# A change to a kernel

A Trainium2 kernel in raw Bass. Each change is traced through the code before it is run; then its result is given, and at the end why.

## The inputs

From the reference program:

~~~python
D_MODEL = 1024
BATCH = 1
SEQ = 512
DEPTH = 2
N_MEM = 256
N_MIXERS = 2
N_GLA = (DEPTH + 1) // 2
N_CONV = DEPTH // 2
GLA_HEADS = 4
GLA_DK = 128
GLA_DV = 256
GLA_QK = GLA_HEADS * GLA_DK
GLA_V = GLA_HEADS * GLA_DV
GLA_GATE_RANK = 16
GLA_GATE_NORM = 16.0
GLA_CHUNK = 64
CONV_CH = D_MODEL
CONV_WIDTH = 31
MEM_HEADS = 4
MEM_DH = 128
MEM_W = MEM_HEADS * MEM_DH
D_FF = 2816
ALPHA = (2 * DEPTH) ** 0.25
BETA = (8 * DEPTH) ** -0.25
LN_EPS = 1e-5
RMS_EPS = 1e-6
GLA_IN = 2 * GLA_QK + 2 * GLA_V + GLA_GATE_RANK + MEM_W
GLA_OUT_IN = GLA_V + MEM_W
CONV_IN = 2 * CONV_CH + MEM_W
CONV_OUT_IN = CONV_CH + MEM_W
kernel_name = "hybrid_gla_conformer_deepnorm_memory"
_drawn_inputs = setup_inputs
def setup_inputs(seed: int = 0) -> dict:
    key = jax.random.key(seed)
    ks = jax.random.split(key, 20)
    nrm = lambda k, shape, s: jax.random.normal(k, shape, jnp.float32) * s
    return {
        "x": nrm(ks[0], (BATCH, SEQ, D_MODEL), 1.0),
        "mem": nrm(ks[1], (BATCH, N_MEM, D_MODEL), 1.0),
        "ln_g": 1.0 + nrm(ks[2], (DEPTH, 3, D_MODEL), 0.01),
        "ln_b": nrm(ks[3], (DEPTH, 3, D_MODEL), 0.01),
        "ffn1_w_gu": nrm(ks[4], (DEPTH, D_MODEL, 2 * D_FF), D_MODEL ** -0.5),
        "ffn1_w_down": nrm(ks[5], (DEPTH, D_FF, D_MODEL), BETA * D_FF ** -0.5),
        "ffn2_w_gu": nrm(ks[6], (DEPTH, D_MODEL, 2 * D_FF), D_MODEL ** -0.5),
        "ffn2_w_down": nrm(ks[7], (DEPTH, D_FF, D_MODEL), BETA * D_FF ** -0.5),
        "mem_w_kv": nrm(ks[8], (DEPTH, D_MODEL, 2 * MEM_W), D_MODEL ** -0.5),
        "gla_w_in": nrm(ks[9], (N_GLA, D_MODEL, GLA_IN), D_MODEL ** -0.5),
        "gla_w_gate2": nrm(ks[10], (N_GLA, GLA_GATE_RANK, GLA_QK), GLA_GATE_RANK ** -0.5),
        "gla_b_gate": nrm(ks[11], (N_GLA, GLA_QK), 0.01),
        "gla_g_onorm": 1.0 + nrm(ks[12], (N_GLA, GLA_DV), 0.01),
        "gla_w_out": nrm(ks[13], (N_GLA, GLA_OUT_IN, D_MODEL), BETA * GLA_OUT_IN ** -0.5),
        "conv_w_in": nrm(ks[14], (N_CONV, D_MODEL, CONV_IN), D_MODEL ** -0.5),
        "conv_w_dw": nrm(ks[15], (N_CONV, CONV_WIDTH, CONV_CH), CONV_WIDTH ** -0.5),
        "conv_b_dw": nrm(ks[16], (N_CONV, CONV_CH), 0.01),
        "conv_ln_g": 1.0 + nrm(ks[17], (N_CONV, CONV_CH), 0.01),
        "conv_ln_b": nrm(ks[18], (N_CONV, CONV_CH), 0.01),
        "conv_w_out": nrm(ks[19], (N_CONV, CONV_OUT_IN, D_MODEL), BETA * CONV_OUT_IN ** -0.5),
    }
def setup_inputs(seed=0):
    import zlib
    import numpy as np
    out = dict(_drawn_inputs(seed))
    spreads = {}
    factors = {'gla_w_gate2': 3.108,
     'gla_b_gate': 24.252,
     'gla_g_onorm': 55.629,
     'conv_b_dw': 8.0,
     'conv_ln_g': 53.668,
     'conv_ln_b': 54.165,
     'mem': 3.328,
     'mem_w_kv': 3.24}
    for name, (base, spread) in spreads.items():
        noise = np.random.default_rng([zlib.crc32(name.encode()), seed]).standard_normal(out[name].shape)
        drawn = base * np.exp(spread * noise) if base else spread * noise
        out[name] = __import__('jax').numpy.asarray(drawn.astype(out[name].dtype))
    for name, factor in factors.items():
        out[name] = (out[name] * factor).astype(out[name].dtype)
    return out
~~~

## The kernel

This version passes the check below. Parts that the changes do not touch are left out, as marked.

~~~python
from contextlib import ExitStack
import concourse.bass as bass
from concourse import mybir
ALU = mybir.AluOpType
ACT = mybir.ActivationFunctionType
F32 = mybir.dt.float32
F32R = mybir.dt.float32r
I32 = mybir.dt.int32
AX_X = mybir.AxisListType.X
P = 128
SEQ = 512
D = 1024
# ... lines 13 to 16 left out
FF = 2816
FK = FF // P
HEADS = 4
# ... lines 20 to 22 left out
RANK = 16
# ... lines 24 to 29 left out
GATE_NORM = 16.0
# ... lines 31 to 35 left out
ROW_BDW = 2 * ROW_B
ROW_CG, ROW_CB = ROW_BDW + DK, ROW_BDW + 2 * DK
ROW_GATE = ROW_BDW + 3 * DK
ROW_ONORM = ROW_GATE + HEADS
ROWS = ROW_ONORM + 2
KV_N = 0
N_FFN = FK + 16
FFN_N = [8, 70, 108, 168]
GLA_N, GLA_OUT_N = 46, 62
# ... lines 45 to 51 left out
LN_FFN = [0, 2, 3, 6]
# ... lines 53 to 63 left out
DOWN_BANKS = [(6, 7), (0, 1), (2, 3), ((0, 1), (2, 3))]
# ... lines 65 to 68 left out
def x_base(ln, h=1):
# ... lines 70 to 76 left out
def build(nc, a, out):
    kv_dram = nc.dram_tensor("kv_scratch", (DEPTH, P, 2048), F32, kind="Internal").ap()
    with ExitStack() as ctx:
        def sem(name):
            return ctx.enter_context(nc.semaphore(name))
# ... lines 82 to 92 left out
        prm = sb("prm", [P, ROWS])
# ... lines 94 to 99 left out
        xhi = sb("xhi", [P, DK, SEQ], F32R)
        xlo = sb("xlo", [P, DK, SEQ], F32R)
        u = sb("u", [P, DK, SEQ])
        raw = sb("raw", [P, 2, 8, 256])
        whi = sb("whi", [P, 2, 8, 256], F32R)
        wlo = sb("wlo", [P, 2, 8, 256], F32R)
        scratch = sb("scratch", [P, 9, SEQ])
        usum, qsum, shift, delta, rstd = (scratch[:, i, :] for i in range(5))
        sq = [scratch[:, 5, :], scratch[:, 6, :]]
        act_out = [scratch[:, 7, :], scratch[:, 8, :]]
# ... lines 110 to 118 left out
        h_hi, h_lo = views(("h_hi", [P, FK, SEQ], F32R), ("h_lo", [P, FK, SEQ], F32R))
        qkv, mo_hi_g, mo_lo_g, qm_g, bk, ke, v_tok = views(
            ("qkv", [P, 16, SEQ], F32), ("mo_hi_g", [P, HEADS, SEQ], F32R), ("mo_lo_g", [P, HEADS, SEQ], F32R),
            ("qm_g", [P, HEADS, SEQ], F32), ("bk", [P, HEADS, SEQ], F32), ("ke", [P, HEADS, SEQ], F32),
# ... lines 123 to 127 left out
            ("y_lo", [P, 8, SEQ], F32R), ("y_hi", [P, 8, SEQ], F32R))
        conv_in, _, qm_c, mo_hi_c, mo_lo_c, kv_c, pp_c, c_lo, cin_hi, cin_lo = views(
            ("conv_in", [P, DK, PAD + SEQ], F32), ("align_c", [P, SEQ - DK * PAD % SEQ], F32), ("qm_c", [P, HEADS, SEQ], F32),
            ("mo_hi_c", [P, HEADS, SEQ], F32R), ("mo_lo_c", [P, HEADS, SEQ], F32R),
            ("kv_c", [P, 2048], F32), ("pp_c", [P, 2048], F32), ("c_lo", [P, DK, SEQ], F32R),
# ... lines 133 to 144 stand in the diff
        qm_of = [qm_g, qm_c]
        mo_hi_of, mo_lo_of = [mo_hi_g, mo_hi_c], [mo_lo_g, mo_lo_c]
        bank = [ctx.enter_context(nc.psum_tensor(f"bank{i}", [P, SEQ], F32)) for i in range(8)]
        spare_hi, spare_lo = xhi[:, :, HALF:SEQ], xlo[:, :, HALF:SEQ]
        def mean_at(ln):
            return bank[6][:, :] if HALVED[ln] == DK else bank[5][:, HALF:SEQ]
        rows_loaded, mem_loaded, x_loaded, consts, gate_w_loaded = (
            sem(n) for n in ("rows_loaded", "mem_loaded", "x_loaded", "consts", "gate_w_loaded"))
        raw_loaded = [sem("raw_loaded0"), sem("raw_loaded1")]
        hi_ready, lo_ready, w_used = sem("hi_ready"), sem("lo_ready"), sem("w_used")
        tr_done, tr_evac = sem("tr_done"), sem("tr_evac")
        mem_hi_ready, mem_ready = sem("mem_hi_ready"), sem("mem_ready")
        kv_evac, kvv_done, kvv_evac, kv_stored, kv_loaded = (
            sem(n) for n in ("kv_evac", "kvv_done", "kvv_evac", "kv_stored", "kv_loaded"))
        silu_done, mul_done, h_hi_done, h_done = (
            sem(n) for n in ("silu_done", "mul_done", "h_hi_done", "h_done"))
        y_even, y_evac, res_done, u0_ready, u_acc, q_acc, sq_done = (
            sem(n) for n in ("y_even", "y_evac", "res_done", "u0_ready", "u_acc", "q_acc", "sq_done"))
        shift_mm, shift_ready, stats_mm, stat_step, var_ready, rs_ready, rstd_diag, mean_mm, rstd_mm = (
            sem(n) for n in ("shift_mm", "shift_ready", "stats_mm", "stat_step", "var_ready",
                             "rs_ready", "rstd_diag", "mean_mm", "rstd_mm"))
# ... lines 166 to 173 stand in the diff
                             "pt_mm", "pt_evac", "mo_mm", "mo_hi_done", "mo_done"))
        kdt_mm, kdt_evac, att_mm, att_evac, ds_mm, state_done, o_mm, o_read, ss_done = (
            sem(n) for n in ("kdt_mm", "kdt_evac", "att_mm", "att_evac", "ds_mm", "state_done",
                             "o_mm", "o_read", "ss_done"))
        reset_done, att_clear = sem("reset_done"), sem("att_clear")
        rms_mm, rms_var, rms_rs, rms_diag, rms_bcast, y_scaled, y_ready, y_hi_done, y_done, gla_masks = (
            sem(n) for n in ("rms_mm", "rms_var", "rms_rs", "rms_diag", "rms_bcast", "y_scaled",
                             "y_ready", "y_hi_done", "y_done", "gla_masks"))
        conv_evac, glu_done, taps_done, conv_pad, tap_split, cin_hi_done, cin_done = (
            sem(n) for n in ("conv_evac", "glu_done", "taps_done", "conv_pad", "tap_split",
                             "cin_hi_done", "cin_done"))
        fin_mm, fin_act, fin_dve, out_stored = (sem(n) for n in ("fin_mm", "fin_act", "fin_dve", "out_stored"))
        block = ctx.enter_context(nc.Block())
        @block.sync
        def _(sp):
            def load(n, s, src, free=None):
                if not isinstance(n, int) or n >= 2:
                    sp.wait_ge(lo_ready, n - 1 if free is None else free)
                sp.dma_start(raw[:, s, 0:src.shape[1], 0:src.shape[2]], src).then_inc(raw_loaded[s], 16)
            def cols(w, c0, width=256):
                return w[:, :, bass.ds(c0, width)]
# ... lines 195 to 219 left out
            def load_parameters():
                r0 = 0
                for name, rows in (("ln_g", DEPTH * 3 * DK), ("ln_b", DEPTH * 3 * DK), ("conv_b_dw", DK),
                                   ("conv_ln_g", DK), ("conv_ln_b", DK), ("gla_b_gate", HEADS), ("gla_g_onorm", 2)):
# ... lines 224 to 230 left out
            for layer in range(DEPTH):
                w = a["mem_w_kv"][layer].rearrange("(k p) n -> p k n", p=P)
                for c in range(4):
                    n = KV_N + 4 * layer + c
                    load(n, n % 2, cols(w, c * 256))
                    if n == 1:
                        sp.dma_start(xin[:, :, :], a["x"][0].rearrange("(b p) d -> p b d", p=P)).then_inc(x_loaded, 16)
                        load_parameters()
            ffn(0)
# ... lines 240 to 248 stand in the diff
            with sp.Fori(0, 6) as i:
                load(n + 4 + 2 * i, 0, cols(w, i * 512))
                load(n + 5 + 2 * i, 1, cols(w, i * 512 + 256))
            out_proj(a["gla_w_out"][0], GLA_OUT_N)
# ... lines 253 to 256 left out
            with sp.Fori(0, 2) as i:
                load(n + 2 * i, 0, cols(w, i * 256))
                load(n + 2 * i + 1, 1, cols(w, i * 256 + D))
            load(n + 4, 0, cols(w, 2 * D))
            load(n + 5, 1, cols(w, 2 * D + 256))
            sp.wait_ge(x_ready, x_base(LN_FFN[2]) + DK)
            sp.dma_start(kv_of[1], kv_dram[1]).then_inc(kv_loaded, 16)
            load(n + 6, 0, cols(w, 768))
# ... lines 265 to 269 left out
            to = out[0].rearrange("(b p) d -> p b d", p=P)
            for k in range(DK):
                sp.wait_ge(fin_act, k + 1)
                sp.dma_start(to[:, 0:2, k * P:(k + 1) * P], out_tok[:, k, 0:2, :]).then_inc(out_stored, 16)
            for k in range(DK):
# ... lines 275 to 278 left out
                sp.dma_start(to[:, 2:4, k * P:(k + 1) * P], out_tok[:, k, 2:4, :]).then_inc(out_stored, 16)
            sp.wait_ge(out_stored, 16 * 2 * DK)
        @block.gpsimd
        def _(pool):
            def split_lo(n, s, kc=8, width=256, after_dve=False):
                pool.wait_ge(hi_ready, n + 1)
                if after_dve:
                    pool.wait_ge(lo_ready, n)
                nc.gpsimd.tensor_tensor(wlo[:, s, 0:kc, 0:width], raw[:, s, 0:kc, 0:width],
                                        whi[:, s, 0:kc, 0:width].bitcast(F32), ALU.subtract).then_inc(lo_ready, 1)
            def lo_of(base, ks, tok, lo, hi):
                for k in ks:
# ... lines 291 to 293 left out
                    nc.gpsimd.tensor_tensor(lo[:, k, tok], u[:, k, tok], hi[:, k, tok].bitcast(F32),
                                            ALU.subtract).then_inc(x_ready, 1)
            def rsqrt(ln, h):
                part = slice(blocks(ln, h)[0], blocks(ln, h)[-1] + 1)
                pool.wait_ge(var_ready, UNIT[ln] + h + 1)
                nc.gpsimd.tensor_tensor(rs[:, part], var[:, part], minus_half[:, part], ALU.pow).then_inc(rs_ready, 1)
            def norm(ln):
                rsqrt(ln, 0)
                lo_of(x_base(ln, 0), range(DK), tokens(ln, 0), xlo, xhi)
                rsqrt(ln, 1)
                lo_of(x_base(ln, 1), range(DK), tokens(ln, 1), xlo, xhi)
# ... lines 305 to 310 left out
            for k in range(DK):
                pool.wait_ge(mem_hi_ready, 2 * k + 2)
                nc.gpsimd.tensor_tensor(mem_lo[:, k, :], kv_t[:, 0, k, :],
                                        mem_hi[:, k, :].bitcast(F32), ALU.subtract).then_inc(mem_ready, 1)
            lo_of(0, range(DK), slice(0, SEQ), xlo, xhi)
            pool.wait_ge(tap_split, 1)
            nc.gpsimd.tensor_tensor(w_tap_lo[:, :], w_dw[:, PE_C * WIDTH:DK * WIDTH], w_tap_hi[:, :].bitcast(F32),
                                    ALU.subtract).then_inc(tap_split, 1)
            norm(LN_FFN[0])
            nc.gpsimd.memset(att_mask, 1.0).then_inc(gla_masks, 1)
            pool.wait_ge(gla_masks, 1)
            m = att_mask.rearrange("p (b i) -> p b i", b=TB)
            nc.gpsimd.affine_select(out=m, in_=m, compare_op=ALU.is_ge, fill=0.0, base=0,
# ... lines 324 to 331 stand in the diff
            split_lo(GLA_N + 14, 0)
            pool.wait_ge(rms_var, 1)
            nc.gpsimd.tensor_tensor(rms_r, rms_v, minus_half, ALU.pow).then_inc(rms_rs, 1)
            split_lo(GLA_N + 15, 1)
            with pool.Fori(0, 2) as q:
                split_lo(GLA_OUT_N + 4 * q, 0, A_K)
                split_lo(GLA_OUT_N + 4 * q + 1, 1, A_K)
                split_lo(GLA_OUT_N + 4 * q + 3, 1, B_K, after_dve=True)
            norm(LN_GLA_OUT)
            norm(LN_FFN[1])
            norm(LN_FFN[2])
# ... lines 343 to 345 left out
            split_lo(CONV_OUT_N + 4, 0, A_K, after_dve=True)
            split_lo(CONV_OUT_N + 5, 1, A_K)
# ... lines 348 to 352 left out
        def _(act):
            def split_hi(turn, s, kc=8, width=256, late=False, used=None):
                n = 2 * turn + s
                if isinstance(n, int) and n >= N_CHUNKS:
                    return
                if not isinstance(n, int) or n >= 2:
                    act.wait_ge(w_used, n - 1 if used is None else used)
                loads = turn + 1 if not isinstance(turn, int) or n < DIAG_N else turn - 1
                if late:
                    loads = turn - 1
                act.wait_ge(raw_loaded[s], 16 * loads)
                nc.scalar.copy(whi[:, s, 0:kc, 0:width], raw[:, s, 0:kc, 0:width]).then_inc(hi_ready, 1)
# ... lines 365 to 419 left out
            def out_proj(ln, n0):
# ... lines 421 to 427 left out
                split_hi(t0 + 2, 1, A_K)
                split_hi(t0 + 3, 0, B_K)
                split_hi(t0 + 3, 1, B_K)
                squares(ln, 2)
                norm(ln, t0 + 4)
            def affine(ln, h, ks, hi, g_row, b_row, func=ACT.Identity):
                tok, done = tokens(ln, h), DK * (UNIT[ln] + h)
                def rounded(k):
                    act.wait_ge(affine_done, done + k + 1)
                    nc.scalar.copy(hi[:, k, tok], u[:, k, tok]).then_inc(x_hi_ready, 1)
                for k in ks:
                    act.wait_ge(normed, done + k + 1)
                    nc.scalar.activation(u[:, k, tok], u[:, k, tok], func, scale=prm[:, g_row + k:g_row + k + 1],
                                         bias=prm[:, b_row + k:b_row + k + 1]).then_inc(affine_done, 1)
                    if k > ks[0] and hi is not None:
# ... lines 443 to 456 stand in the diff
                ffn_pair(f, 0, True)
                with act.Fori(1, FK // 2 - 1) as i:
                    ffn_pair(f, i, True)
                ffn_pair(f, FK // 2 - 1, False)
# ... lines 461 to 467 stand in the diff
                act.wait_ge(neg_max_done, g + 1)
                if g:
                    act.wait_ge(pt_mm, 2 * g)
                for b in range(TB):
                    nc.scalar.activation(probs[:, b, :], bank[4 + b // 2][:, (b % 2) * 256:(b % 2) * 256 + 256],
                                         ACT.Exp, scale=MEM_SCALE, bias=neg_max[:, b:b + 1],
                                         accum_out=row_sum[:, b:b + 1]).then_inc(p_exp, 1)
            def probs_back(m, h):
                g = HEADS * m + h
# ... lines 477 to 480 left out
                nc.scalar.copy(probs_t[:, 0, :], bank[6][:, :]).then_inc(pt_evac, 1)
                if m == 1:
                    act.wait_ge(pt_mm, 2 * g + 2)
                    nc.scalar.copy(probs_t[:, 1, :], bank[7][:, :]).then_inc(pt_evac, 1)
            def mo_hi_copy(m, h):
                g = HEADS * m + h
                act.wait_ge(mo_mm, g + 1)
                nc.scalar.copy(mo_hi_of[m][:, h, :], bank[7][:, :]).then_inc(mo_hi_done, 1)
            def x_part(k0):
                for k in range(k0, k0 + 4):
                    act.wait_ge(tr_done, 1 + DK + k)
                    nc.scalar.copy(u[:, k, :], bank[4 + k % 4][:, :]).then_inc(tr_evac, 1)
                    act.wait_ge(tr_evac, 1 + k)
                    nc.scalar.copy(xhi[:, k, :], u[:, k, :]).then_inc(x_hi_ready, 1)
            for k in range(DK):
                act.wait_ge(tr_done, 1 + k)
                nc.scalar.copy(kv_t[:, 0, k, :], bank[4 + k % 4][:, 0:NMEM]).then_inc(mem_hi_ready, 1)
                act.wait_ge(mem_hi_ready, 2 * k + 1)
                nc.scalar.copy(mem_hi[:, k, :], kv_t[:, 0, k, :]).then_inc(mem_hi_ready, 1)
                if k % 4 == 3:
                    split_hi(0, k // 4)
            for n in range(8):
                act.wait_ge(w_used, n + 1)
                split_hi(n // 2 + 1, n % 2)
                for t in range(2):
                    if n == 0 and t == 0:
                        act.wait_ge(mem_ready, DK)
                    nc.scalar.copy(kv_t[:, n // 4, 2 * (n % 4) + t, :], bank[2 * (n % 2) + t][:, 0:NMEM]).then_inc(kv_evac, 1)
                if n < 2:
                    x_part(4 * n)
                if n == 2:
                    act.wait_ge(tr_done, 2 * DK + 1)
                    nc.scalar.copy(prm[:, :], bank[4][:, 0:ROWS]).then_inc(tr_evac, 1)
                    act.wait_ge(tr_done, 2 * DK + 2)
                    nc.scalar.copy(w_dw[:, :], bank[5][:, 0:DK * WIDTH]).then_inc(tr_evac, 1)
                    act.wait_ge(tr_evac, DK + 2)
                    nc.scalar.copy(w_tap_hi[:, :], w_dw[:, PE_C * WIDTH:DK * WIDTH]).then_inc(tap_split, 1)
            for j in range(4):
                act.wait_ge(kvv_done, j + 1)
                nc.scalar.copy(kv_v[:, j // 2, j % 2, :], bank[4 + j][:, :]).then_inc(kvv_evac, 1)
            act.wait_ge(kvv_evac, 4)
            for layer in range(DEPTH):
                act.dma_start(kv_dram[layer, :, 0:1024],
                              kv_t[:, layer, 0:4, :].rearrange("p h m -> p (h m)")).then_inc(kv_stored, 16)
                act.dma_start(kv_dram[layer, :, 1024:2048],
# ... lines 526 to 549 stand in the diff
                                     scale=1.0 / GATE_NORM).then_inc(exps, 1)
                act.wait_ge(prods, 4 * h + 2)
# ... lines 552 to 569 stand in the diff
                    step(4 + j)
                else:
                    act.wait_ge(w_used, GLA_N + 4 + j + 1)
                for t in range(2):
                    to_sbuf(qkv[:, 2 * j + t, :], 2 * (j % 2) + t)
                if j >= 6:
# ... lines 576 to 583 stand in the diff
                if j >= 3 and j < 7:
                    decays(j - 3)
            for e in range(8):
                if e == 6:
                    mo_hi_copy(0, 3)
                act.wait_ge(vt_mm, e + 1)
                nc.scalar.copy(v_tok[:, :, e * P:(e + 1) * P],
                               bank[V_BANK[e]][:, :].rearrange("p (b e) -> p b e", b=TB)).then_inc(v_evac, 1)
            def kd_evac(h):
                act.wait_ge(kdt_mm, h + 1)
                nc.scalar.copy(bk[:, h, :], bank[4][:, :]).then_inc(kdt_evac, 1)
            kd_evac(0)
            for h in range(HEADS):
                if h + 1 < HEADS:
                    kd_evac(h + 1)
                for e, tmp in ((0, exp_a), (1, exp_b)):
                    b = bank[2 * (h % 2) + e][:, :]
                    act.wait_ge(o_mm, 2 * h + e + 1)
                    nc.scalar.copy(u[:, 2 * h + e, :], b).then_inc(o_read, 1)
# ... lines 603 to 605 left out
            for j in range(4):
                step(12 + j, 8 if j < 2 else A_K)
                for t in range(2):
                    nc.scalar.activation(r_act[:, 2 * j + t, :], bank[2 * (j % 2) + t][:, :], ACT.Silu).then_inc(gla_evac, 1)
                for k in (range(0, 4) if j == 2 else range(4, 8) if j == 3 else ()):
# ... lines 611 to 613 left out
                    nc.scalar.copy(y_hi[:, k, :], u[:, k, :]).then_inc(y_hi_done, 1)
# ... lines 615 to 675 left out
            for t in range(2):
                c = PE_C + t
                nc.scalar.activation(u[:, c, :], bank[2 + t][:, :], ACT.Identity,
                                     bias=prm[:, ROW_BDW + c:ROW_BDW + c + 1]).then_inc(conv_evac, 1)
# ... lines 680 to 703 left out
        def _(dve):
            def split_lo(n, s, kc=8, width=256):
                dve.wait_ge(hi_ready, n + 1)
                if not isinstance(n, int) or n:
                    dve.wait_ge(lo_ready, n)
                nc.vector.tensor_tensor(wlo[:, s, 0:kc, 0:width], raw[:, s, 0:kc, 0:width],
                                        whi[:, s, 0:kc, 0:width].bitcast(F32), ALU.subtract).then_inc(lo_ready, 1)
# ... lines 711 to 755 left out
            def residual_pair(ln, p, n_used, coef, banks):
                for t in range(2):
# ... lines 758 to 764 left out
                    else:
                        dve.wait_ge(w_used, n_used)
                    nc.vector.scalar_tensor_tensor(out=u[:, d, :], in0=bank[banks[t]][:, :], scalar=coef, in1=u[:, d, :],
                                                   op0=ALU.mult, op1=ALU.add).then_inc(y_evac, 1)
# ... lines 769 to 773 left out
            def half_block(ln, h, d, n_used, coef, banks):
                tok, no = tokens(ln, h), half_no(ln, h, d)
                dve.wait_ge(res_done, RES_BASE[ln] + RES_PER[ln] * (d + 1))
                if h == 1 and d == 7:
                    dve.wait_ge(w_used, n_used)
                else:
                    dve.wait_ge(y_even, EVEN_BASE[ln] + 3 + 2 * h + d - 6 + 1)
                nc.vector.scalar_tensor_tensor(out=u[:, d, tok], in0=bank[banks[h][d % 2]][:, tok], scalar=coef,
                                               in1=u[:, d, tok], op0=ALU.mult, op1=ALU.add).then_inc(y_half, 1)
# ... lines 783 to 787 left out
                nc.vector.tensor_tensor(usum[:, tok], usum[:, tok], u[:, d, tok], ALU.add).then_inc(u_half, 1)
            def half_square(ln, h, d):
                tok, no = tokens(ln, h), half_no(ln, h, d)
                if d == HALVED[ln]:
                    dve.wait_ge(q_acc, ACC_BASE[ln] + HALVED[ln] - 1)
                else:
# ... lines 794 to 800 stand in the diff
                scaled_x(ln, 7)
                half_block(ln, 0, 6, None, coef, banks)
                half_block(ln, 0, 7, None, coef, banks)
                half_square(ln, 0, 6)
                half_square(ln, 0, 7)
                norm(ln, 0)
                half_block(ln, 1, 6, None, coef, banks)
                half_block(ln, 1, 7, n_used, coef, banks)
# ... lines 809 to 815 stand in the diff
                dve.wait_ge(lo_ready, n)
                nc.vector.tensor_tensor(spare_lo[:, 0:DOWN_K[2], :], raw[:, 0, 0:DOWN_K[2], :],
                                        spare_hi[:, 0:DOWN_K[2], :].bitcast(F32), ALU.subtract).then_inc(lo_ready, 1)
            def residual_ffn(f, ln, n0):
                for p in range(4):
                    if p == 3:
                        spare_split_lo(n0 + 14)
                    else:
                        split_lo(n0 + 4 * p + 2, 0, DOWN_K[2])
                    split_lo(n0 + 4 * p + 3, 1, DOWN_K[3])
                    if p < 3:
# ... lines 827 to 833 stand in the diff
                    if p == 1:
                        split_lo(n0 + 6, 0)
                norm_by_halves(ln, n0 + 8, 1.0, OUT_BANKS[3], n0 + 8)
            def diagonal(to, values, b):
                return nc.vector.tensor_scalar(to[:, b * P:(b + 1) * P], ident[:, :], values[:, b:b + 1], None, ALU.mult)
            def diagonals(to, values, done, bs=range(TB)):
                for b in bs:
                    last = diagonal(to, values, b)
                last.then_inc(done, 1)
            def norm(ln, h):
                unit, tok, bs = UNIT[ln] + h, tokens(ln, h), blocks(ln, h)
                part, c0, nb = slice(bs[0], bs[-1] + 1), 2 * bs[0], len(bs)
                dve.wait_ge(stats_mm, unit + 1)
                nc.vector.tensor_scalar(mean_sq[:, c0:c0 + 2 * nb], bank[5][:, c0:c0 + 2 * nb], 1.0 / D, None,
                                        ALU.mult).then_inc(stat_step, 1)
                dve.wait_ge(stat_step, 3 * unit + 1)
                nc.vector.tensor_tensor(sq_mean[:, part], mean_sq[:, c0:c0 + nb], mean_sq[:, c0:c0 + nb],
                                        ALU.mult).then_inc(stat_step, 1)
                dve.wait_ge(stat_step, 3 * unit + 2)
                nc.vector.tensor_tensor(var[:, part], mean_sq[:, c0 + nb:c0 + 2 * nb], sq_mean[:, part],
                                        ALU.subtract).then_inc(stat_step, 1)
                dve.wait_ge(stat_step, 3 * unit + 3)
                nc.vector.tensor_scalar(var[:, part], var[:, part], 0.0, LN_EPS, ALU.max, ALU.add).then_inc(var_ready, 1)
                def centre(k):
                    nc.vector.scalar_tensor_tensor(out=u[:, k, tok], in0=mean_at(ln), scalar=-1.0 / D, in1=u[:, k, tok],
                                                   op0=ALU.mult, op1=ALU.add).then_inc(centred, 1)
                def scale(k):
                    dve.wait_ge(centred, DK * unit + k + 1)
                    nc.vector.tensor_tensor(u[:, k, tok], u[:, k, tok], bank[7][:, tok], ALU.mult).then_inc(normed, 1)
                dve.wait_ge(mean_mm, unit + 1)
                for k in range(3):
                    centre(k)
                dve.wait_ge(rs_ready, unit + 1)
                diagonals(diag_rstd, rs, rstd_diag, bs)
                for k in range(3, DK):
                    centre(k)
                dve.wait_ge(rstd_mm, unit + 1)
                for k in range(DK):
                    scale(k)
# ... lines 873 to 878 left out
            def maxima(m, h):
# ... lines 880 to 886 left out
                nc.vector.tensor_scalar(neg_max, row_max, -MEM_SCALE, None, ALU.mult).then_inc(neg_max_done, 1)
            def normalise(m, h):
                g = HEADS * m + h
                probs = pp_of[m][:, 0:1024].rearrange("p (b m) -> p b m", b=TB)
                dve.wait_ge(p_exp, 4 * g + 4)
                nc.vector.reciprocal(inv_sum, row_sum).then_inc(inv_done, 1)
                dve.wait_ge(inv_done, g + 1)
                for b in range(TB):
                    nc.vector.tensor_scalar(probs[:, b, :], probs[:, b, :], inv_sum[:, b:b + 1], None,
                                            ALU.mult).then_inc(p_norm, 1)
            def probs_back(m, h):
                g = HEADS * m + h
# ... lines 899 to 903 left out
            def mo_lo_part(m, h):
                dve.wait_ge(mo_hi_done, HEADS * m + h + 1)
                nc.vector.tensor_tensor(mo_lo_of[m][:, h, :], bank[7][:, :], mo_hi_of[m][:, h, :].bitcast(F32),
                                        ALU.subtract).then_inc(mo_done, 1)
            for n in range(10):
                split_lo(n, n % 2)
            ffn(0)
            dve.wait_ge(x_ready, x_base(LN_FFN[0]) + DK)
# ... lines 912 to 927 stand in the diff
                    dve.wait_ge(exps, 4 * h)
                b_h = bk[:, h, :].rearrange("p (c s) -> p c s", s=CHUNK)
                nc.vector.tensor_tensor(gate_t.rearrange("p (c s) -> p c s", s=CHUNK),
                                        b_h[:, :, CHUNK - 1:CHUNK].to_broadcast([P, NCH, CHUNK]), b_h,
                                        ALU.subtract).then_inc(prods, 1)
                dve.wait_ge(exps, 4 * h + 1)
                nc.vector.scalar_tensor_tensor(out=qkv[:, h, :], in0=qkv[:, h, :], scalar=GLA_SCALE, in1=exp_a,
                                               op0=ALU.mult, op1=ALU.mult).then_inc(prods, 1)
                dve.wait_ge(exps, 4 * h + 2)
# ... lines 937 to 945 stand in the diff
                if h == 2:
                    decayed(1)
# ... lines 948 to 956 stand in the diff
                mo_lo_part(0, h)
            dve.wait_ge(gla_masks, 3)
            dve.wait_ge(vt_mm, 8)
            for t in range(2):
# ... lines 961 to 969 left out
            for h in range(HEADS):
                s_h = states[:, h % 2, :, :]
                for c in range(7):
# ... lines 973 to 975 left out
                    add = bank[6 + c % 2][:, (c // 2 % 2) * 256:(c // 2 % 2) * 256 + 256]
                    if c == 0:
                        nc.vector.tensor_copy(s_h[:, 0, :], add).then_inc(state_done, 1)
                    else:
                        dve.wait_ge(state_done, 7 * h + c)
                        nc.vector.scalar_tensor_tensor(out=s_h[:, c, :], in0=s_h[:, c - 1, :],
                                                       scalar=exp_last[:, h, c:c + 1], in1=add,
                                                       op0=ALU.mult, op1=ALU.add).then_inc(state_done, 1)
# ... lines 984 to 986 left out
                nc.vector.tensor_tensor(ke[:, h, :], exp_a, exp_b, ALU.add).then_inc(ss_done, 1)
            dve.wait_ge(rms_mm, 1)
            nc.vector.tensor_scalar(rms_v, bank[4][:, 0:16], 1.0 / 256, RMS_EPS, ALU.mult, ALU.add).then_inc(rms_var, 1)
# ... lines 990 to 1097 left out
        def _(pe):
# ... lines 1099 to 1103 left out
            def mm3_half(h, to, w_hi, w_lo, k, t, hi, lo, k_in, start, stop):
# ... lines 1105 to 1107 left out
                return nc.tensor.matmul(to[:, tok], w_lo[:, k, w], hi[:, k_in, tok], start=False, stop=stop,
                                        skip_group_check=True)
            def chunk(n, s, banks, ready=None):
                pe.wait_ge(lo_ready, n + 1)
                if ready is not None:
                    last = by_halves(s, banks, xhi, xlo, ready, True)
                else:
                    for k in range(DK):
                        for t, b in enumerate(banks):
                            last = mm3(bank[b][:, :], s, k, t, xhi[:, k, :], xlo[:, k, :], k == 0, k == DK - 1)
                last.then_inc(w_used, 1)
# ... lines 1119 to 1134 left out
            def sums(ln, h):
# ... lines 1136 to 1140 left out
                nc.tensor.matmul(mean_at(ln), ones[:, :], usum[:, tok], start=True, stop=True,
                                 skip_group_check=True).then_inc(mean_mm, 1)
                for j, x in enumerate((usum, qsum)):
# ... lines 1144 to 1147 left out
                    for b in bs:
                        c = 2 * bs[0] + len(bs) * j + b - bs[0]
                        last = nc.tensor.matmul(bank[5][:, c:c + 1], x[:, b * P:(b + 1) * P], ones[:, 0:1],
                                                start=(HALVED[ln] == DK and c == 0), stop=(j == 1 and b == bs[-1]),
                                                skip_group_check=True)
                last.then_inc(stats_mm, 1)
            def spread_rstd(ln, h):
                tok = tokens(ln, h)
                pe.wait_ge(rstd_diag, UNIT[ln] + h + 1)
                nc.tensor.matmul(bank[7][:, tok], ones[:, :], diag_rstd[:, tok], start=True, stop=True,
                                 skip_group_check=True).then_inc(rstd_mm, 1)
# ... lines 1159 to 1175 left out
            def first_chunks(ln, n, banks0, banks1):
                for h in range(2):
                    pe.wait_ge(lo_ready, n + 1)
                    last = fed_half(ln, h, 0, banks0)
                    if h:
                        last.then_inc(w_used, 1)
                    else:
                        pe.wait_ge(lo_ready, n + 2)
                        pe.wait_ge(y_half, half_no(ln, 1, 7) + 1)
                    for k in range(DK):
                        for t, b in enumerate(banks1):
                            last = mm3_half(h, bank[b], whi[:, 1], wlo[:, 1], k, t, xhi, xlo, k, h == 0 and k == 0, k == DK - 1)
                        if h == 0 and k == (3 if len(banks1) == 2 else DK - 1):
                            spread_rstd(ln, 1)
                    if h:
                        last.then_inc(w_used, 1)
# ... lines 1192 to 1224 left out
            def down_halves(f):
                ln, n = LN_FFN[f], FFN_N[f] + FK + 12
                def part(h, c):
# ... lines 1228 to 1365 left out
            for n in range(8):
                pe.wait_ge(lo_ready, n + 1)
# ... lines 1368 to 1374 left out
                last.then_inc(w_used, 1)
# ... lines 1376 to 1379 left out
            def kv_values():
                pe.wait_ge(kv_evac, 16)
                pe.wait_ge(tr_evac, 10)
                for layer in range(DEPTH):
                    for j in range(MB):
                        for h in range(HEADS):
                            last = nc.tensor.transpose(bank[4 + 2 * layer + j][:, h * P:(h + 1) * P],
                                                       kv_t[:, layer, 4 + h, j * P:(j + 1) * P], ident[:, :])
                        last.then_inc(kvv_done, 1)
            pe.wait_ge(kv_evac, 14)
            ffn(0, kv_values)
            n0 = GLA_N
# ... lines 1392 to 1418 stand in the diff
            qkv_chunk(4)
            outputs(0, 1)
            scores(0, 2)
            qkv_chunk(5)
# ... lines 1423 to 1428 left out
            pe.wait_ge(p_exp, 16)
            for e in range(8):
                pe.wait_ge(gla_evac, 5 + 8 + e + 1 if e < 2 else max(5 + 8 + e + 1, 19))
                if 4 <= e < 6:
                    pe.wait_ge(v_evac, e - 3)
# ... lines 1434 to 1439 left out
                last.then_inc(vt_mm, 1)
            def keys_and_att(h):
                pe.wait_ge(prods, 4 * h + 4)
# ... lines 1443 to 1464 left out
            for h in range(HEADS):
# ... lines 1466 to 1471 left out
                for e in range(2):
                    to = bank[2 * (h % 2) + e]
                    if h >= 2:
                        pe.wait_ge(o_read, 4 * (h - 2) + 2 * e + 2)
                    cols = slice(h * 256 + e * P, h * 256 + (e + 1) * P)
# ... lines 1477 to 1608 left out
~~~

## The check

Each version is built for the chip and then run in the instruction-level simulator with its race detector on. The run must end, and the outputs must be finite and agree with the reference within bounds. A version can fail by a data race, a semaphore race, a deadlock, NaN or inf, wrong values, a read of memory that it has not written, or a refusal by the build. The simulator fills memory that was never written with NaN and refuses most reads of bytes that still belong to an earlier tile.

## Change 1, to the kernel above

~~~diff
--- before.py
+++ after.py
@@ -133,12 +133,13 @@
             ("cin_hi", [P, 2, PAD + SEQ], F32R), ("cin_lo", [P, 2, PAD + SEQ], F32R))
         c_hi, = views(("c_hi", [P, DK, SEQ], F32R))
         out_tok = raw[:, :, :, :].rearrange("p s k n -> p (s k n)").rearrange("p (k b e) -> p k b e", k=DK, b=TB)
-        Z_BANK = [6, 7, 3, 4]
+        Z_BANK = [6, 7, 5, 4]
         V_BANK = [4, 5, 0, 1, 4, 5, 6, 7]
         att_mask, reset, exp_a, exp_b, gate_t = usum, qsum, shift, delta, rstd
         att = [att0[:, :, :], sq[0].rearrange("p (b i) -> p b i", b=TB)]
-        a_t = sq[1][0:RANK, :]
-        w_gate2 = act_out[0][0:RANK, :]
+        a_t = sq[1][0:2 * RANK, :]
+        w_gate2 = act_out[0][0:2 * RANK, :]
+        gate_exp = [shift, delta, act_out[1], sq[0]]
         uflat = u[:, :, :].rearrange("p k s -> p (k s)")
         kv_of = [uflat[:, 0:2048], kv_c[:, :]]
         pp_of = [uflat[:, 2048:4096], pp_c[:, :]]
@@ -166,8 +167,8 @@
         y_half, u_half, sq_half, q_half = (sem(n) for n in ("y_half", "u_half", "sq_half", "q_half"))
         centred, normed, affine_done, x_hi_ready, x_ready = (
             sem(n) for n in ("centred", "normed", "affine_done", "x_hi_ready", "x_ready"))
-        gla_evac, z_mm, gate_act, gate_chain, vt_mm, v_evac, exps, prods = (
-            sem(n) for n in ("gla_evac", "z_mm", "gate_act", "gate_chain", "vt_mm", "v_evac",
+        gla_evac, z_mm, gate_act, gate_in, gate_chain, vt_mm, v_evac, exps, prods = (
+            sem(n) for n in ("gla_evac", "z_mm", "gate_act", "gate_in", "gate_chain", "vt_mm", "v_evac",
                              "exps", "prods"))
         scores_mm, max_done, neg_max_done, p_exp, inv_done, p_norm, pt_mm, pt_evac, mo_mm, mo_hi_done, mo_done = (
             sem(n) for n in ("scores_mm", "max_done", "neg_max_done", "p_exp", "inv_done", "p_norm",
@@ -240,9 +241,9 @@
             w = a["gla_w_in"][0].rearrange("(k p) n -> p k n", p=P)
             n = GLA_N
             load(n, 0, cols(w, 3088))
-            load(n + 1, 1, cols(w, 3072, P))
-            load(n + 2, 0, cols(w, 3344, P))
-            load(n + 3, 1, cols(w, 3472, P))
+            load(n + 1, 1, cols(w, 3344))
+            load(n + 2, 0, cols(w[:, 0:4, :], 3072, RANK))
+            load(n + 3, 1, cols(w[:, 4:8, :], 3072, RANK))
             sp.wait_ge(x_ready, x_base(LN_FFN[0]) + DK)
             sp.wait_ge(kv_stored, 64)
             sp.dma_start(kv_of[0], kv_dram[0]).then_inc(kv_loaded, 16)
@@ -324,8 +325,11 @@
                                     pattern=[[0, TB], [1, P]], channel_multiplier=-1).then_inc(gla_masks, 1)
             pool.wait_ge(gla_masks, 2)
             nc.gpsimd.memset(m[0:CHUNK, :, CHUNK:P], 0.0).then_inc(gla_masks, 1)
-            split_lo(GLA_N + 2, 0, 8, P, after_dve=True)
-            split_lo(GLA_N + 3, 1, 8, P)
+            for s in range(2):
+                pool.wait_ge(hi_ready, GLA_N + 2 + s + 1)
+                pool.wait_ge(lo_ready, GLA_N + 2 + s)
+                nc.gpsimd.tensor_tensor(whi[:, s, 0:4, RANK:2 * RANK], raw[:, s, 0:4, 0:RANK],
+                                        whi[:, s, 0:4, 0:RANK].bitcast(F32), ALU.subtract).then_inc(lo_ready, 1)
             with pool.Fori(0, 5) as i:
                 split_lo(GLA_N + 4 + 2 * i, 0)
                 split_lo(GLA_N + 5 + 2 * i, 1)
@@ -443,14 +447,14 @@
                         rounded(k - 1)
                 if hi is not None:
                     rounded(ks[-1])
-            def norm(ln, turn, width=256, late=False):
+            def norm(ln, turn, late=False):
                 def of(h, *ks):
                     affine(ln, h, ks, xhi, ROW_G + LN_ROW[ln] * DK, ROW_B + LN_ROW[ln] * DK)
                 split_hi(turn, 0, late=late, used=2 * turn - 3 if ln in LN_FFN else None)
                 half_squares(ln, 0, range(6, DK))
                 of(0, 0, 1, 2, 3, 4, 5)
                 half_squares(ln, 1, range(6, DK))
-                split_hi(turn, 1, 8, width, late=late)
+                split_hi(turn, 1, late=late)
                 of(0, 6, 7)
                 of(1, *range(DK))
             def ffn(f):
@@ -461,7 +465,7 @@
                 for p in range(4):
                     down_pair(f, p)
                 if f < 3:
-                    norm(LN_FFN[f], (FFN_N[f] + FK) // 2 + 8, P if f == 0 else 256)
+                    norm(LN_FFN[f], (FFN_N[f] + FK) // 2 + 8)
             def exps_of(m, h):
                 g = HEADS * m + h
                 probs = pp_of[m][:, 0:1024].rearrange("p (b m) -> p b m", b=TB)
@@ -526,24 +530,26 @@
                               kv_v[:, layer, :, :].rearrange("p b e -> p (b e)")).then_inc(kv_stored, 16)
             ffn(0)
             t0, n0 = GLA_N // 2, GLA_N
-            act.dma_start(w_gate2, a["gla_w_gate2"][0]).then_inc(gate_w_loaded, 16)
+            for r in range(2):
+                act.dma_start(w_gate2[RANK * r:RANK * r + RANK, :], a["gla_w_gate2"][0]).then_inc(gate_w_loaded, 16)
             def step(j, kc=8, width=256):
                 act.wait_ge(w_used, GLA_N + j + 1)
                 split_hi(t0 + (j + 2) // 2, j % 2, kc, width)
-            def gate(h):
-                act.wait_ge(z_mm, h + 1)
-                act.wait_ge(gate_chain, 3 * h + 1)
-                nc.scalar.activation(exp_a, bank[Z_BANK[h]][:, :], ACT.Abs,
-                                     bias=prm[:, ROW_GATE + h:ROW_GATE + h + 1]).then_inc(gate_act, 1)
-                act.wait_ge(gate_act, 3 * h + 1)
-                nc.scalar.activation(exp_a, exp_a, ACT.Exp, scale=-1.0).then_inc(gate_act, 1)
-                act.wait_ge(gate_act, 3 * h + 2)
-                nc.scalar.activation(exp_a, exp_a, ACT.Ln, bias=1.0).then_inc(gate_act, 1)
+            def gates():
+                for h in range(HEADS):
+                    act.wait_ge(gate_in, h + 1)
+                    nc.scalar.activation(gate_exp[h], bk[:, h, :], ACT.Abs).then_inc(gate_act, 1)
+                for h in range(HEADS):
+                    act.wait_ge(gate_act, h + 1)
+                    nc.scalar.activation(gate_exp[h], gate_exp[h], ACT.Exp, scale=-1.0).then_inc(gate_act, 1)
+                for h in range(HEADS):
+                    act.wait_ge(gate_act, HEADS + h + 1)
+                    nc.scalar.activation(gate_exp[h], gate_exp[h], ACT.Ln, bias=1.0).then_inc(gate_act, 1)
             def decays(h):
                 b_h = bk[:, h, :]
                 if h:
                     act.wait_ge(prods, 4 * h)
-                act.wait_ge(gate_chain, 3 * HEADS + 1)
+                act.wait_ge(gate_chain, 2 * HEADS + 1)
                 nc.scalar.activation(exp_a, b_h, ACT.Exp, scale=1.0 / GATE_NORM).then_inc(exps, 1)
                 nc.scalar.activation(exp_b, b_h, ACT.Exp, scale=-1.0 / GATE_NORM).then_inc(exps, 1)
                 nc.scalar.activation(exp_last[:, h, :], bk[:, h, CHUNK - 1:SEQ:CHUNK], ACT.Exp,
@@ -552,18 +558,17 @@
                 nc.scalar.activation(exp_a, gate_t, ACT.Exp, scale=1.0 / GATE_NORM).then_inc(exps, 1)
             def to_sbuf(dst, b):
                 nc.scalar.copy(dst, bank[b][:, :]).then_inc(gla_evac, 1)
-            step(0, 8, P)
+            step(0, 4, RANK)
             to_sbuf(qm_g[:, 0, :], 0)
             to_sbuf(qm_g[:, 1, :], 1)
-            step(1, 8, P)
-            nc.scalar.copy(a_t, bank[2][0:RANK, :]).then_inc(gla_evac, 1)
+            step(1, 4, RANK)
+            to_sbuf(qm_g[:, 2, :], 2)
+            to_sbuf(qm_g[:, 3, :], 3)
             step(2)
-            to_sbuf(qm_g[:, 2, :], 3)
-            gate(0)
+            act.wait_ge(w_used, GLA_N + 4)
+            nc.scalar.copy(a_t, bank[4][0:2 * RANK, :]).then_inc(gla_evac, 1)
             step(3)
-            to_sbuf(qm_g[:, 3, :], 2)
-            gate(1)
-            gate(2)
+            gates()
             exps_of(0, 0)
             for j in range(8):
                 if j < 6:
@@ -576,8 +581,6 @@
                     step(4 + j)
                 if j % 2:
                     probs_back(0, j // 2)
-                    if j == 1:
-                        gate(3)
                 elif j:
                     mo_hi_copy(0, j // 2 - 1)
                     exps_of(0, j // 2)
@@ -794,7 +797,7 @@
                     dve.wait_ge(q_half, no)
                 dve.wait_ge(sq_half, no + 1)
                 nc.vector.tensor_tensor(qsum[:, tok], qsum[:, tok], sq[d % 2][:, tok], ALU.add).then_inc(q_half, 1)
-            def norm_by_halves(ln, n_used, coef, banks, n, width=256):
+            def norm_by_halves(ln, n_used, coef, banks, n):
                 if n is not None:
                     split_lo(n, 0)
                 scaled_x(ln, 6)
@@ -809,7 +812,7 @@
                 half_square(ln, 1, 6)
                 half_square(ln, 1, 7)
                 if n is not None:
-                    split_lo(n + 1, 1, 8, width)
+                    split_lo(n + 1, 1)
                 norm(ln, 1)
             def spare_split_lo(n):
                 dve.wait_ge(hi_ready, n + 1)
@@ -827,7 +830,7 @@
                         split_lo(n0 + 4 * p + 4, 0, DOWN_K[0])
                         residual_pair(ln, p, n0 + 4 * p + 4, 0.5, DOWN_BANKS[p])
                         split_lo(n0 + 4 * p + 5, 1, DOWN_K[1])
-                norm_by_halves(ln, n0 + 16, 0.5, DOWN_BANKS[3], n0 + 16 if f < 3 else None, P if f == 0 else 256)
+                norm_by_halves(ln, n0 + 16, 0.5, DOWN_BANKS[3], n0 + 16 if f < 3 else None)
             def residual_out(ln, n0):
                 for p in range(3):
                     residual_pair(ln, p, n0 + 4 * (p // 2) + 3 + p % 2, 1.0, OUT_BANKS[p])
@@ -912,16 +915,21 @@
             nc.vector.memset(reset, 1.0).then_inc(reset_done, 1)
             dve.wait_ge(reset_done, 1)
             nc.vector.memset(reset[:, 0:SEQ:CHUNK], 0.0).then_inc(gate_chain, 1)
-            def gate(h):
-                dve.wait_ge(gate_act, 3 * h + 3)
-                nc.vector.tensor_scalar(gate_t, bank[Z_BANK[h]][:, :], prm[:, ROW_GATE + h:ROW_GATE + h + 1], 0.0,
-                                        ALU.add, ALU.min).then_inc(gate_chain, 1)
-                dve.wait_ge(gate_chain, 3 * h + 2)
-                nc.vector.tensor_tensor(gate_t, gate_t, exp_a, ALU.subtract).then_inc(gate_chain, 1)
-                dve.wait_ge(gate_chain, 3 * h + 3)
-                nc.vector.tensor_tensor_scan(bk[:, h, :], reset, gate_t, 0.0, ALU.mult, ALU.add).then_inc(gate_chain, 1)
+            def gates():
+                for h in range(HEADS):
+                    dve.wait_ge(z_mm, h + 1)
+                    nc.vector.tensor_scalar(bk[:, h, :], bank[Z_BANK[h]][:, :], prm[:, ROW_GATE + h:ROW_GATE + h + 1], None,
+                                            ALU.add).then_inc(gate_in, 1)
+                for h in range(HEADS):
+                    dve.wait_ge(gate_in, h + 1)
+                    dve.wait_ge(gate_act, 2 * HEADS + h + 1)
+                    nc.vector.scalar_tensor_tensor(out=gate_exp[h], in0=bk[:, h, :], scalar=0.0, in1=gate_exp[h],
+                                                   op0=ALU.min, op1=ALU.subtract).then_inc(gate_chain, 1)
+                    dve.wait_ge(gate_chain, 2 * h + 2)
+                    nc.vector.tensor_tensor_scan(bk[:, h, :], reset, gate_exp[h], 0.0, ALU.mult, ALU.add).then_inc(gate_chain, 1)
+                dve.wait_ge(gate_chain, 2 * HEADS + 1)
             def decayed(h):
-                dve.wait_ge(gate_chain, 3 * HEADS + 1)
+                dve.wait_ge(gate_chain, 2 * HEADS + 1)
                 if h == 0:
                     dve.wait_ge(gla_evac, 5 + 8)
                 else:
@@ -937,9 +945,7 @@
                 nc.vector.tensor_tensor(ke[:, h, :], qkv[:, 4 + h, :], exp_b, ALU.mult).then_inc(prods, 1)
                 dve.wait_ge(exps, 4 * h + 4)
                 nc.vector.tensor_tensor(qkv[:, 4 + h, :], qkv[:, 4 + h, :], exp_a, ALU.mult).then_inc(prods, 1)
-            gate(0)
-            gate(1)
-            gate(2)
+            gates()
             for h in range(HEADS):
                 maxima(0, h)
                 normalise(0, h)
@@ -948,9 +954,7 @@
                 elif h == 3:
                     decayed(3)
                 probs_back(0, h)
-                if h == 0:
-                    gate(3)
-                elif h == 1:
+                if h == 1:
                     decayed(0)
                 elif h == 2:
                     decayed(2)
@@ -1392,27 +1396,33 @@
             def gate(h):
                 nc.tensor.matmul(bank[Z_BANK[h]][:, :], w_gate2[:, h * P:(h + 1) * P], a_t, start=True, stop=True).then_inc(z_mm, 1)
             def qkv_chunk(j):
-                pe.wait_ge(gla_evac, (2, 5)[j] if j < 2 else 5 + 2 * (j - 1))
+                pe.wait_ge(gla_evac, (2, 4)[j] if j < 2 else 5 + 2 * (j - 1))
                 chunk(n0 + 4 + j, j % 2, (2 * (j % 2), 2 * (j % 2) + 1))
-            first_chunks(LN_FFN[0], n0, (0, 1), (2,))
-            chunk(n0 + 2, 0, (3,))
-            pe.wait_ge(gla_evac, 3)
-            pe.wait_ge(gate_w_loaded, 16)
-            gate(0)
-            gate(1)
-            chunk(n0 + 3, 1, (2,))
-            pe.wait_ge(gla_evac, 4)
-            gate(2)
+            def low_rank():
+                for s in range(2):
+                    pe.wait_ge(lo_ready, n0 + 2 + s + 1)
+                    for k in range(4):
+                        both = (whi[:, s, k, 0:2 * RANK], xhi[:, 4 * s + k, :], bank[4][0:2 * RANK, :])
+                        low = (whi[:, s, k, 0:RANK], xlo[:, 4 * s + k, :], bank[4][0:RANK, :])
+                        first = s == 0 and k == 0
+                        for part in ((both, low) if first else (low, both)):
+                            w, x, to = part
+                            last = nc.tensor.matmul(to, w, x, start=(first and part is both),
+                                                    stop=(s == 1 and k == 3 and part is both), skip_group_check=True)
+                    last.then_inc(w_used, 1)
+            first_chunks(LN_FFN[0], n0, (0, 1), (2, 3))
+            low_rank()
+            pe.wait_ge(gla_evac, 5)
+            pe.wait_ge(gate_w_loaded, 32)
+            for h in range(HEADS):
+                gate(h)
+            pe.wait_ge(gate_in, HEADS)
             scores(0, 0)
             qkv_chunk(0)
-            pe.wait_ge(gate_chain, 10)
             qkv_chunk(1)
-            pe.wait_ge(p_exp, 4)
-            gate(3)
             transposes(0, 0)
             qkv_chunk(2)
             outputs(0, 0)
-            pe.wait_ge(gate_chain, 13)
             scores(0, 1)
             qkv_chunk(3)
             transposes(0, 1)
~~~

### Trace

1. The hunks, in order.
- Views: `Z_BANK` becomes [6, 7, 5, 4]; `a_t` and `w_gate2` grow to 32 partitions; `gate_exp` names scratch rows 2, 3, 8 and 5.
- Semaphores: `gate_in` is added.
- SP loads: chunk n+1 is 256 columns from 3344. Chunks n+2 and n+3 are 16 columns from 3072, for k 0..3 and k 4..7.
- Pool: the n+2 and n+3 low parts go to `whi[:, s, 0:4, 16:32]`.
- ACT and DVE norms: the `width` argument goes.
- ACT: two DMAs for `w_gate2`, new `gates()`, a new evacuation order, and the `gate_chain` wait becomes 9.
- DVE: `gates()` is restructured around `bk` and `gate_exp`.
- PE: `low_rank()` in bank 4, `first_chunks` with banks (2, 3), four gates together, and moved waits.

2. Columns. Q and K take 0..1023, V 1024..2047, and the output gate 2048..3071. The rank columns are 3072..3087 and the memory query 3088..3599. Chunk n covers memory heads 0 and 1, and n+1 covers 3344..3599, heads 2 and 3. Chunks n+2 and n+3 take `w[:, 0:4, :]` and `w[:, 4:8, :]`, which fill `raw[:, s, 0:4, 0:16]`. `low_rank` pairs slot s, index k with `xhi[:, 4 * s + k, :]`, so the contraction is complete.

3. Is chunk n+1 split over its full width everywhere? GLA_N = 46 = 8 + 22 + 16. ACT `split_hi(turn, 1, late=late)` and DVE `split_lo(n + 1, 1)` both default to 8 x 256, as does the load. The printed norm callers pass no width. Some callers lie in omitted lines.

4. `first_chunks(..., (0, 1), (2, 3))`. `DOWN_BANKS[3]` leaves half 1 of the residual in banks 2 and 3. Can chunk n+1 overwrite it? `pe.wait_ge(y_half, half_no(ln, 1, 7) + 1)` precedes banks1, and block 7 of half 1 is the last reader. The start flag is set only at h = 0, k = 0, once per bank, so half 1 finds clear bits. `spread_rstd(ln, 1)` moves to k == 3, which the function provides for two banks. It waits for the second unit's `rstd_diag`, issued by DVE after the first unit's scales, so bank 7 is not being read for half 0.
DVE puts `split_lo(n + 1, 1)` before `norm(ln, 1)`, so `lo_ready` n+2 does not wait on that spread. No cycle appears.

5. Weight slots. With n = 46, `step(0, 4, RANK)` waits for `w_used` 47, then writes `whi` slot 0 for chunk 48; its last reader was chunk 46. Pool at s = 0 waits for `hi_ready` 49 and `lo_ready` 48, subtracts, and raises `lo_ready` to 49. At s = 1 it waits for 50 and 49 and raises it to 50. Columns 16..31 of the slot were last read by chunk 46 or 47 on PE. ACT waited for those, and Pool waits for ACT. The `lo_ready` 48 wait also separates DVE's increments from Pool's.
SP `load(n + 4, 0)` waits for `lo_ready` 49, after Pool has read `raw` slot 0; `load(n + 5, 1)` waits for 50. ACT `step(2)` waits for `w_used` 49 before refilling `whi` slot 0, and PE raised that after waiting for Pool's write. Pool's operands are all SBUF, in disjoint columns. These close.

6. `low_rank` flags. For s = 0, k = 0 the order is `both` with start=True, then `low` with start=False. `both` writes partitions 0..31 of bank 4 and `low` adds to 0..15. The Trainium skill's PSUM page says that a start clears the bank's bits in the written quadrant and that later matmuls add where a bit is set. All rows 0..31 lie in quadrant 0 and `both` covers them, so no row meets stale data. Later trips run `low` then `both`, with no start. At s = 1, k = 3 the stop is on `both`, the last matmul. Each s gives one `w_used`: 49, then 50.
Values: rows 0..15 hold hi·xhi + hi·xlo and rows 16..31 hold lo·xhi. `w_gate2` holds the same 16 rows twice, so a K = 32 matmul sums both parts. That equals the former three-product result.

7. Was bank 4 free? All x halves reach PE before `first_chunks` ends, and those come after DVE's norm work and after the FFN banks' evacuation. ACT copies bank 4 into `a_t` after `w_used` GLA_N + 4 = 50, as `gla_evac` 5. PE waits for 5 before `gate(3)` overwrites bank 4.
Bank 5 held mean and statistics, bank 7 rstd, and bank 6 the down sums of pair 0, which DVE's `residual_pair` read before the norm. DVE's `centre` and `scale` reads come before `normed`, hence before the x values PE consumed. The z writes are ordered.

8. `gla_evac` counts. qm 0 and 1 give 2, qm 2 and 3 give 4, and `a_t` gives 5. `qkv_chunk(0)` needs 2 for banks 0 and 1; `qkv_chunk(1)` needs 4 for banks 2 and 3. The later 5 + 2(j - 1) still holds, since the total before the loop stays 5. Bank 2 and 3 copies follow `w_used` 48 from `step(1)`, the end of chunk n+1.

9. The two `w_gate2` DMAs share one semaphore. An intermediate count proves nothing by the Trainium skill's DMA page, yet the only printed wait is 32, the full total. Both sets of partitions, 0..15 and 16..31, are written before `gate(0)`. `a_t` has all 32 rows from one copy.

10. Gate handshake. DVE waits for `z_mm` 1..4, writes `bk[:, h, :]` and raises `gate_in` to 4. ACT's Abs waits for h+1. Exp h waits for `gate_act` h+1, and Ln h waits for 4+h+1. DVE waits for 8+h+1, the Ln of that head. `gate_chain` starts at 1 from the memset; head h gives 2h+2 and 2h+3. The scan waits for 2h+2, exact for h = 0 (2) and h = 3 (8). The final value 9 equals `2 * HEADS + 1` in `decays` and `decayed`.
The formula is min(z, 0) - ln(1 + exp(-|z|)), with the bias already in `bk`. The scan overwrites `bk` after its reads by Abs (implied by Ln) and by the min instruction (waited for).

11. Are the `gate_exp` rows free? Row 2 served earlier norms, row 3 (`delta`) had no earlier use, row 5 held squares read by DVE, and row 8 held FFN activations read by DVE. ACT's first Abs follows `gate_in`, a later DVE completion than those reads. Dropping the old `gate_chain` wait on ACT therefore loses no ordering. Row 7 holds `w_gate2` and row 6 `a_t`; neither is in the list. `exp_a` and `exp_b` are rewritten only in `decays`, after 9. `att[1]` shares row 5, but DVE's att stage comes after `vt_mm` 8.
`bk` aliases the FFN hidden arena. PE had finished those matmuls before `z_mm`.

12. The removed PE waits, `gate_chain` 10 and 13 and `p_exp` 4, guarded banks 3, 5, 6 and 7 against gate reads and bank 4 against gate(3). `pe.wait_ge(gate_in, HEADS)` now comes before `scores(0, 0)`, with all four z banks read. Only DVE reads z now, so ACT has no bank read left open.

13. Deadlock? PE waits for `gate_in` 4, DVE needs only `z_mm` 4, and PE issues all four gates first. ACT's `gates()` needs only `gate_in`; before it, `step(3)` needs `w_used` 50 and the load released by `lo_ready` 50. DVE's second loop needs ACT's Ln. `maxima(0, 0)` follows, and ACT's `exps_of(0, 0)` follows its own `gates()`. `qkv_chunk(0)` needs `gla_evac` 2 and Pool's `lo_ready`. No cycle is found.

14. Weighing. No fault was found in the printed lines. The riskiest new access is `gate(3)` writing bank 4 over the low-rank sums and then `scores(0, 0)` reusing it. `pe.wait_ge(gla_evac, 5)` and `pe.wait_ge(gate_in, HEADS)` close these. Remaining risk lies in omitted lines and in builder rules for narrow float32r matmuls, on which the Trainium skill does not say more. The forecast is a pass.

Verdict before the run: it passes the check (chance of passing: 87 in 100).

### Result

The version passed the check.

## Why change 1 passed

A near version failed with a data race:

~~~text
PsumBankConflict: PSUM bank conflict (core 0): Activation READ(bank6) and the earlier DVE READ(bank6) both use PSUM bank 6, partitions 0-31, and nothing orders them: the earlier instruction is DVE instruction #176 and engine Activation is only synchronized with DVE instructions through #173.
[cut]
~~~

From that version to this one (the hunks that bear on the fault; one other is left out):

~~~diff
--- before.py
+++ after.py
@@ -538,7 +538,6 @@
             def gates():
                 for h in range(HEADS):
-                    act.wait_ge(z_mm, h + 1)
-                    nc.scalar.activation(gate_exp[h], bank[Z_BANK[h]][:, :], ACT.Abs,
-                                         bias=prm[:, ROW_GATE + h:ROW_GATE + h + 1]).then_inc(gate_act, 1)
+                    act.wait_ge(gate_in, h + 1)
+                    nc.scalar.activation(gate_exp[h], bk[:, h, :], ACT.Abs).then_inc(gate_act, 1)
                 for h in range(HEADS):
                     act.wait_ge(gate_act, h + 1)
@@ -920,12 +919,14 @@
                 for h in range(HEADS):
                     dve.wait_ge(z_mm, h + 1)
-                    nc.vector.tensor_scalar(bk[:, h, :], bank[Z_BANK[h]][:, :], prm[:, ROW_GATE + h:ROW_GATE + h + 1], 0.0,
-                                            ALU.add, ALU.min).then_inc(gate_min, 1)
+                    nc.vector.tensor_scalar(bk[:, h, :], bank[Z_BANK[h]][:, :], prm[:, ROW_GATE + h:ROW_GATE + h + 1], None,
+                                            ALU.add).then_inc(gate_in, 1)
                 for h in range(HEADS):
-                    dve.wait_ge(gate_min, h + 1)
+                    dve.wait_ge(gate_in, h + 1)
                     dve.wait_ge(gate_act, 2 * HEADS + h + 1)
-                    nc.vector.tensor_tensor(gate_t, bk[:, h, :], gate_exp[h], ALU.subtract).then_inc(gate_chain, 1)
+                    nc.vector.scalar_tensor_tensor(out=gate_exp[h], in0=bk[:, h, :], scalar=0.0, in1=gate_exp[h],
+                                                   op0=ALU.min, op1=ALU.subtract).then_inc(gate_chain, 1)
                     dve.wait_ge(gate_chain, 2 * h + 2)
-                    nc.vector.tensor_tensor_scan(bk[:, h, :], reset, gate_t, 0.0, ALU.mult, ALU.add).then_inc(gate_chain, 1)
+                    nc.vector.tensor_tensor_scan(bk[:, h, :], reset, gate_exp[h], 0.0, ALU.mult, ALU.add).then_inc(gate_chain, 1)
+                dve.wait_ge(gate_chain, 2 * HEADS + 1)
             def decayed(h):
                 dve.wait_ge(gate_chain, 2 * HEADS + 1)
@@ -1416,6 +1417,5 @@
             for h in range(HEADS):
                 gate(h)
-            pe.wait_ge(gate_act, HEADS)
-            pe.wait_ge(gate_min, HEADS)
+            pe.wait_ge(gate_in, HEADS)
             scores(0, 0)
             qkv_chunk(0)
~~~

The weakest place is the first read of the gate banks. In the near version ACT (`act.wait_ge(z_mm, h + 1)`, then Abs on `bank[Z_BANK[h]]`) and DVE (`dve.wait_ge(z_mm, h + 1)`, then `tensor_scalar` on the same bank) both started after the same matmul, and nothing ordered the two reads. The message reports two reads of bank 6, partitions 0-31, by Activation and DVE. `Z_BANK[0]` is 6, so this is likely the h = 0 pair; the ids are not mapped to lines.

The rule comes from the message and from the Trainium skill's PSUM page: two engines on one bank and quadrant collide, reads against reads included.

This version lets DVE alone read the bank. It writes z plus bias into `bk[:, h, :]` and raises `gate_in`; ACT waits with `act.wait_ge(gate_in, h + 1)` and takes Abs from `bk`, which is SBUF. `pe.wait_ge(gate_in, HEADS)` holds `scores(0, 0)` until all four bank reads are done. The min moved into the later `scalar_tensor_tensor`, since Abs needs the unclipped value.

The kernel before change 1 also had both engines read the bank, but there `dve.wait_ge(gate_act, 3 * h + 3)` put the DVE read after ACT's Abs, Exp and Ln.

On a chip. No chip run of this version is shown, and a pass in the simulator leaves that open.

The trace in hindsight. The forecast was right. Step 12 decided it: "Only DVE reads z now", with `pe.wait_ge(gate_in, HEADS)` before `scores(0, 0)`; step 10 supplied the ACT wait.
Step 12 is false in "guarded banks 3, 5, 6 and 7": the old `Z_BANK` was [6, 7, 3, 4], so `gate_chain` 10 covered gate reads of 6, 7 and 3, and 13 those of 4. Bank 5 was no gate bank.
Step 14 put bank 4 first as the risk; the near run failed on bank 6.
Steps 3, 4, 7 and 11 rested partly on left-out norm callers, evacuations and views. Step 11's "rewritten only in `decays`" is unproved, because lines using `tmp` are left out. The pass settles, for the simulator, the doubt over narrow float32r matmuls.

To carry over. When a change lets two of TensorE, ScalarE and VectorE use one PSUM bank and quadrant after the same matmul wait, check that they are ordered, for instance by a semaphore, even if both only read, or that one engine reads the bank and passes the value on through SBUF, with a wait for it as `gate_in` gives here.
